# A change to a kernel

A Trainium2 kernel in raw Bass. Each change is traced through the code before it is run; then its result is given, and at the end why.

## The inputs

From the reference program:

~~~python
D_MODEL = 1024
BATCH = 1
SEQ = 512
DEPTH = 4
N_MIXERS = 3
N_MLA_LAYERS = (DEPTH + 2) // 3
N_SWA_LAYERS = (DEPTH + 1) // 3
N_FOX_LAYERS = DEPTH // 3
BLOCK = 128
NEG_INF = -1e30
RMS_EPS = 1e-6
LN_EPS = 1e-5
DEEPNORM_ALPHA = (2 * DEPTH) ** 0.25
DEEPNORM_BETA = (8 * DEPTH) ** -0.25
MLA_HEADS = 16
MLA_NOPE_DIM = 64
MLA_ROPE_DIM = 32
MLA_V_DIM = 64
MLA_Q_RANK = 384
MLA_KV_RANK = 256
ROPE_THETA = 10000.0
MLA_WIDTH = MLA_HEADS * MLA_V_DIM
MLA_IN = MLA_Q_RANK + MLA_KV_RANK + MLA_ROPE_DIM + MLA_WIDTH
SWA_Q_HEADS = 16
SWA_KV_HEADS = 4
SWA_GROUP = SWA_Q_HEADS // SWA_KV_HEADS
SWA_HEAD_DIM = 64
WINDOW = 128
SWA_WIDTH = SWA_Q_HEADS * SWA_HEAD_DIM
SWA_KV_WIDTH = SWA_KV_HEADS * SWA_HEAD_DIM
SWA_IN = 2 * SWA_WIDTH + 2 * SWA_KV_WIDTH
FOX_HEADS = 16
FOX_HEAD_DIM = 64
FOX_WIDTH = FOX_HEADS * FOX_HEAD_DIM
FOX_IN = 4 * FOX_WIDTH + FOX_HEADS
DEPTH_2 = 1
HEAD_DIM = 64
MIX_WIDTH = D_MODEL
GROUP_WIDTH = MIX_WIDTH // 4
CONV_WIDTH = 3
IDX_HEADS = 8
def setup_inputs(seed=0):
    out = dict(first_inputs(seed))
    for name, value in second_inputs(seed + 1).items():
        if name != "x":
            out[name + "_2"] = value
    return out
def setup_inputs(seed=0):
    import zlib
    import numpy as np
    out = dict(_drawn_inputs(seed))
    spreads = {}
    factors = {'mla_q_norm': 8.0, 'mla_kv_norm': 8.0, 'swa_sinks': 7.72, 'g_ple_2': 23.548}
    for name, (base, spread) in spreads.items():
        noise = np.random.default_rng([zlib.crc32(name.encode()), seed]).standard_normal(out[name].shape)
        drawn = base * np.exp(spread * noise) if base else spread * noise
        out[name] = jnp.asarray(drawn.astype(out[name].dtype))
    for name, factor in factors.items():
        out[name] = (out[name] * factor).astype(out[name].dtype)
    return out
~~~

## The kernel

This version passes the check below. Parts that the changes do not touch are left out, as marked.

~~~python
from contextlib import ExitStack
import numpy as np
import concourse.bass as bass
from concourse import mybir
F32 = mybir.dt.float32
F32R = mybir.dt.float32r
I32 = mybir.dt.int32
ALU = mybir.AluOpType
ACT = mybir.ActivationFunctionType
P = 128
S = 512
T = S // P
# ... lines 13 to 19 left out
BIG = 1e32
HD = 64
# ... lines 22 to 35 left out
REL_L = 640
BUCKETS = 32
# ... lines 38 to 46 left out
def plan_units(w):
    units = []
    def tile(name, src, c0, n=P):
        units.append((name, KD, n, [(None, 0, n, reads(src, c0, c0 + n))], 0))
    def values(src, c0):
        for half in range(2):
            units.append(("v", KD // 2, 256, [(None, 0, 256, reads(src[half * 512:(half + 1) * 512, :], c0, c0 + 256))], 0))
# ... lines 54 to 56 left out
    def mla(j):
        w_in, wq, wkv = w["mla_w_in"][j], w["mla_w_q_up"][j], w["mla_w_kv_up"][j]
        for i in range(5):
            tile("c", w_in, i * P)
        units.append(("krope", KD, P, [(None, 0, QH, reads(w_in, QR + KVR - HD, QR + KVR + ROPE))], 1))
        def gate(i):
            tile("gate", w_in, QR + KVR + ROPE + i * P)
        def queries(h):
            units.append(("q_up", QR // P, 2 * P,
                          [(None, i * P, QH, reads(wq, (h + i) * QH, (h + i + 1) * QH)) for i in range(2)], 1))
        for i in MLA_GATES[0]:
            gate(i)
        for g in range(HEADS // GROUP):
            queries(GROUP * g)
            for i in MLA_GATES[1].get(g, ()):
                gate(i)
            loads = []
            for k in range(KVR // P):
                src = wkv[k * P:(k + 1) * P, g * 512:(g + 1) * 512].rearrange("p (h c) -> p h c", c=2 * HD)
                loads += [(k, 0, 256, src[:, :, 0:HD]), (k, 256, 256, src[:, :, HD:2 * HD])]
            units.append(("kv_up", KVR // P, 512, loads, 0))
            queries(GROUP * g + 2)
        rows("out", w["mla_w_out"][j], KD)
    mla(0)
# ... lines 81 to 83 left out
    values(swa, D + 256)
# ... lines 85 to 91 left out
    for g in range(4):
        for i in range(2):
            tile("q", fox, (2 * g + i) * P)
            tile("k", fox, D + (2 * g + i) * P)
            if i == 0:
                values(fox, 2 * D + 256 * g)
# ... lines 98 to 100 left out
    mla(1)
# ... lines 102 to 113 left out
    for base in (dq, cq):
        for i in range(2):
            tile("q", w_in, base + i * P)
            tile("k", w_in, base + 256 + i * P)
            if i == 0:
                values(w_in, base + 512)
# ... lines 120 to 128 left out
def build(nc, w, consts, out):
    units = plan_units(w)
    ctx = ExitStack()
    with ctx:
# ... lines 133 to 140 left out
        V = sb("V", [P, T, 256])
        VV = [V, sb("V_odd", [P, T, 256])]
        G = sb("G", [P, 8, S])
        PB = sb("PB", [P, 4096])
        misc = sb("misc", [P, 1152])
# ... lines 146 to 165 left out
        rel_t = sb("rel_t", [BUCKETS + 1, 8])
        scratch = nc.dram_tensor("rel_scratch", [8, P, REL_L], F32, kind="Internal").ap()
# ... lines 168 to 174 left out
        SB = [PB[:, 0:1280], PB[:, 1280:2560]]
        PT = PB[:, 2560:3840]
        vec = [PB[:, 0:1024], PB[:, 1024:2048]]
        YT = PB[:, 2048:3072]
        HT = PB[:, 3072:4096]
# ... lines 180 to 202 left out
        xt_hi, xt_lo = sem("xt_hi"), sem("xt_lo")
# ... lines 204 to 207 left out
        win_in, tri_in, pool_in, p_in, rel_in, onehot_in, rel_dma = (
            sem(n) for n in ("win_in", "tri_in", "pool_in", "p_in", "rel_in", "onehot_in", "rel_dma"))
# ... lines 210 to 213 left out
        own = sem("own")
# ... lines 215 to 225 left out
        class Count:
            def __init__(self):
# ... lines 228 to 233 left out
                self.xt = 0
# ... lines 235 to 246 left out
            n_fix += 2 * unit[4]
            fix_at.append(n_fix)
        def view(t, u, ring):
            _, nk, ncol, _, _ = units[u]
            return t[:, u % ring, 0:nk * ncol].rearrange("p (k n) -> p k n", k=nk)
        def groups_stored(eng, n):
            for b in range(2):
                if (n + 1 - b) // 2:
                    eng.wait_ge(bank_free[b], (n + 1 - b) // 2)
        class Head:
            def __init__(self, q, k, rows, vb, v, keys, scale, bias, dst, gate=None, sink=None, sel=False, packed=0):
                self.q, self.k, self.rows, self.vb, self.v, self.keys, self.scale = q, k, rows, VV[vb], v, keys, scale
                self.bias, self.dst, self.gate, self.sink, self.sel, self.p0 = bias, dst, gate, sink, sel, packed
                self.window = keys is WINDOW_KEYS
                self.at = [sum(keys[:t]) for t in range(T)]
                self.pn = [256, 256, 256, 128] if self.window else [512, 384, 256, 128]
                self.pt = [0, self.pn[0], self.pn[0] + self.pn[1] + 128, self.pn[0] + self.pn[1]]
            def score(self, b, t):
                return SB[b][:, self.at[t]:self.at[t] + self.keys[t]]
            def tiles(self, j):
                return range(j, min(j + 2, T) if self.window else T)
        def causal(h):
            return lambda t: zmask[:, S - CAUSAL_KEYS[t]:S]
        def o_mla(i):
            return (OTh, OTl, 5 + i) if i < 3 else (XTh, XTl, i)
        def mla_heads():
            return [Head(i % 4, 4 + i % 4, QH, i // 4 % 2, i % 4 * HD, CAUSAL_KEYS, MLA_SCALE, causal(i),
                         (*o_mla(i // 2), HD * (i % 2)), gate=i // 2) for i in range(HEADS)]
        def swa_heads():
            return [Head(i % 4, 4 + i // 4, HD, 0, i // 4 * HD, WINDOW_KEYS, SCALE,
                         lambda t, i=i: misc[:, 256 + 256 * (i % 2) + (128 if t == 0 else 0):512 + 256 * (i % 2)],
                         (OTh, OTl, i // 2, HD * (i % 2)), gate=i // 2, sink=i)
                    for i in range(HEADS)]
        def fox_heads():
            return [Head(i % 4, 4 + i % 4, HD + 2, i // 4 % 2, i % 4 * HD, CAUSAL_KEYS, SCALE, causal(i),
                         (OTh, OTl, i // 2, HD * (i % 2)), gate=i // 2) for i in range(HEADS)]
        def rel_heads():
            return [Head(i % 4, 4 + i % 4, HD, i // 4, i % 4 * HD, CAUSAL_KEYS, SCALE,
                         lambda t, h=(i + 4) % 8: G[:, h, S - CAUSAL_KEYS[t]:S],
                         (OTh, OTl, (6, 4)[i // 4] + i % 4 // 2, HD * (i % 2)), sel=i >= 4) for i in range(8)]
        SEL = [None, misc[:, 0:256], misc[:, 256:640], misc[:, 640:1152]]
        WORK = SEL
        RELU = [PB[:, 896:1408], PB[:, 1408:1920]]
        CONV_A, CONV_H, CONV_Y = PB[:, 1920:2432], PB[:, 2446:2960], PB[:, 2976:3488]
        POOL_B = [PB[:, 1920:2448], PB[:, 2448:2976], PB[:, 2976:3504]]
        POOL_W = [PB[:, 3840 + P * c:3840 + P * (c + 1)] for c in range(2)]
# ... lines 293 to 299 stand in the diff
        Y3 = V[:, :, :].rearrange("p a b -> p (a b)")
        V2 = V[:, :, :].rearrange("p (c a) b -> p c (a b)", c=2)
        ff_dst = [(QKh, QKl, m) if m < 8 else (OTh, OTl, m - 8) for m in range(KF_A)]
        ff_dst += [(QKh, QKl, m) for m in range(KF - KF_A)]
        CONSTANTS = [(zmask[:, :], consts["zmask"]),
                     (sink[:, :], w["swa_sinks"][0].partition_broadcast(P)),
                     (bf[:, :], w["fox_b_f"]), (pool_s[:, :], w["pool_scale_2"]), (rel_t[0:BUCKETS, :], w["rel_bias_2"]),
                     (conv_w[:, :, :], w["conv_w_2"]), (qg[:, :, 0:3], w["mla_q_norm"]), (qg[:, :, 3:5], w["mla_kv_norm"])]
        N_CST = 16 * len(CONSTANTS)
        @block.tensor
        def _(pe):
            c = Count()
            def three(o, ah, al, bh, bl, first, last):
                nc.tensor.matmul(o, ah, bh, start=first, stop=False, skip_group_check=True)
                nc.tensor.matmul(o, ah, bl, start=False, stop=False, skip_group_check=True)
                return nc.tensor.matmul(o, al, bh, start=False, stop=last, skip_group_check=True)
            def unit(name):
                assert units[c.u][0] == name, (name, units[c.u][0])
                pe.wait_ge(lo_done, c.u + 1)
                h, l = view(w_hi, c.u, RING), view(w_lo, c.u, RING)
                c.u += 1
                return h, l
            def begin():
                if c.g >= 2:
                    pe.wait_ge(bank_free[c.g % 2], c.g // 2)
                return bank[PROJ + c.g % 2]
            def end(mm):
                mm.then_inc(grp, 1)
                c.g += 1
            def released():
                gone.append((grp, c.g))
            def tile(name, n0=0, src=(XTh, XTl)):
                h, l = unit(name)
                o = begin()
                nk, m = h.shape[1], h.shape[2]
                for k in range(nk):
                    mm = three(o[0:m, 0:S - n0], h[:, k, :], l[:, k, :], src[0][:, k, n0:S], src[1][:, k, n0:S],
                               k == 0, k == nk - 1)
                end(mm)
                released()
            ready, ready_v = {}, {}
            def head_tile(name, *heads):
                tile(name)
                for h in heads:
                    ready[c.head + h] = c.g
            def values(head=0):
                parts = [unit("v"), unit("v")]
                for half in range(2):
                    o = begin()
                    for t in (2 * half, 2 * half + 1):
                        ts = slice(t * P, (t + 1) * P)
                        for k in range(KD):
                            h, l = parts[k // 4]
                            mm = three(o[:, 256 * (t % 2):256 * (t % 2) + 256], XTh[:, k, ts], XTl[:, k, ts],
                                       h[:, k % 4, :], l[:, k % 4, :], k == 0, k == KD - 1)
                    end(mm)
                released()
                released()
                ready_v[c.head + head] = c.g
# ... lines 359 to 420 left out
            def out_rows(name, n, src, first=True, last=True, turned=None, lag=1):
# ... lines 422 to 445 left out
                pe.wait_ge(xt_lo, c.xt)
            def turn_tile(t, src, ready=None):
# ... lines 448 to 452 left out
                for half in range(2):
# ... lines 454 to 458 left out
                    c.xt += 1
            def of(*tiles):
                return lambda k, ts: (tiles[0][:, k, ts], tiles[1][:, k, ts])
            def mla(j):
# ... lines 463 to 467 left out
                for t in range(T):
                    for n, (lo, hi) in enumerate(((0, 3), (3, 5))):
                        for k in range(lo, hi):
                            mm = nc.tensor.matmul(o[:, T * n + t:T * n + t + 1],
                                                  PB[:, S * k + t * P:S * k + (t + 1) * P], ones[:, 0:1],
# ... lines 473 to 488 left out
                    for i in range(2):
                        o = begin()
                        for k in range(3):
                            mm = three(o[:, :], h[:, k, i * P:(i + 1) * P], l[:, k, i * P:(i + 1) * P],
                                       OTh[:, k, :], OTl[:, k, :], k == 0, k == 2)
                        end(mm)
                    released()
                    ready[c.head + h0] = c.g
                def keys_values(h0):
                    h, l = unit("kv_up")
                    for pair in range(2):
                        o = begin()
                        for k in range(2):
                            mm = three(o[:, :], h[:, k, pair * P:(pair + 1) * P], l[:, k, pair * P:(pair + 1) * P],
                                       OTh[:, 3 + k, :], OTl[:, 3 + k, :], k == 0, k == 1)
                        end(mm)
                    for half in range(2):
                        o = begin()
                        for t in (2 * half, 2 * half + 1):
                            ts = slice(t * P, (t + 1) * P)
                            for k in range(2):
                                mm = three(o[:, 256 * (t % 2):256 * (t % 2) + 256], OTh[:, 3 + k, ts], OTl[:, 3 + k, ts],
                                           h[:, k, 256:512], l[:, k, 256:512], k == 0, k == 1)
                        end(mm)
                    released()
                    ready[c.head + h0] = ready_v[c.head + h0] = c.g
                def between(i):
                    g, step = i // GROUP + 1, i % GROUP
                    if g == GROUP:
                        return
                    if step == 0:
                        queries(GROUP * g)
                    if step < len(MLA_GATES[1].get(g, ())):
                        tile("gate")
                    if step == 2:
                        keys_values(GROUP * g)
                    if step == 3:
                        queries(GROUP * g + 2)
                queries(0)
                keys_values(0)
                queries(2)
                pe.wait_ge(kr_done, 6 * (j + 1))
                attention(mla_heads(), between)
                out_rows("out", KD, lambda k, ts: tuple(part[:, o_mla(k)[2], ts] for part in o_mla(k)[:2]), turned=(lambda t: HT) if j else (lambda t: x_tok[:, t, :]),
                         lag=2 if j else 1)
            pe.wait_ge(ident_in, 16)
# ... lines 535 to 540 stand in the diff
            for n in range(2):
# ... lines 542 to 551 stand in the diff
                        head_tile("q", i + GROUP, i + GROUP + 1)
                    else:
                        tile("gate")
            for i in range(GROUP):
                between(i - GROUP)
            attention(swa_heads(), between)
            out_rows("out", KD, of(OTh, OTl), turned=lambda t: x_tok[:, t, :])
            tile("f")
            o = begin()
            pe.wait_ge(fx, 1)
            for t in range(T):
                mm = nc.tensor.transpose(o[:, HEADS * t:HEADS * (t + 1)], FL[:, t * P:(t + 1) * P], ident[0:HEADS, 0:HEADS])
            end(mm)
            o = begin()
            groups_stored(pe, c.g)
            pe.wait_ge(tri_in, 16)
            for t in range(T):
                mm = nc.tensor.matmul(o[0:HEADS, t * P:S], FT[:, t, :], TRI[:, 0:S - t * P], start=(t == 0), stop=(t == T - 1),
                                      skip_group_check=True)
            end(mm)
            def between(i):
                if i < HEADS - GROUP:
                    h, step = i + GROUP, i % GROUP
                    if step % 2 == 0:
                        head_tile("q", h, h + 1)
                        head_tile("k", h, h + 1)
                    elif step == 1:
                        values(h - 1)
                    else:
                        tile("gate")
                        tile("gate")
            for i in range(GROUP):
                between(i - GROUP)
            attention(fox_heads(), between)
            out_rows("out", KD, of(OTh, OTl), turned=lambda t: x_tok[:, t, :])
            mla(1)
            tile("ik")
            h, l = unit("iw")
            o = begin()
            for t in range(1, T):
                for k in range(KD):
                    ts = slice(t * P, (t + 1) * P)
                    mm = three(o[:, IDX_HEADS * (t - 1):IDX_HEADS * t], XTh[:, k, ts], XTl[:, k, ts],
                               h[:, k, :], l[:, k, :], k == 0, k == KD - 1)
            end(mm)
            released()
# ... lines 598 to 621 left out
            def between(i):
                if i < GROUP:
# ... lines 624 to 627 left out
                    elif step == 1:
                        values(h - 1)
# ... lines 630 to 643 left out
            for cc in range(2):
                o = begin()
                pe.wait_ge(p_in, 16)
                for t in range(T):
                    mm = nc.tensor.transpose(o[:, t * P:(t + 1) * P], misc[:, 256 * t + cc * P:256 * t + (cc + 1) * P], ident[:, :])
# ... lines 649 to 678 left out
        def _(sp):
            sp.dma_start(ident[:, :], consts["ident"]).then_inc(ident_in, 16)
# ... lines 681 to 699 left out
        def _(act):
# ... lines 701 to 713 left out
            def advance(n=1):
                for _ in range(n):
                    if not c.early:
                        split(c.u + LEAD)
                    c.early = False
                    c.u += 1
# ... lines 720 to 733 left out
            def pair(slot):
                o = group()
                hi(QKh[0:HD, slot, :], o[0:HD, :])
                hi(QKh[0:HD, slot + 1, :], o[HD:P, :])
# ... lines 738 to 745 left out
            def values(half, vb=0):
                o = group()
                stored(nc.scalar.activation(VV[vb][:, 2 * half:2 * half + 2, :], o[:, :].rearrange("p (t n) -> p t n", t=2), ACT.Copy))
            def value_units(vb=0):
                advance()
                for half in range(2):
                    values(half, vb)
                advance()
# ... lines 754 to 804 left out
            def turned_tile(t):
                ts = slice(t * P, (t + 1) * P)
                for half in range(2):
                    act.wait_ge(xt_done, c.xt + 1)
                    c.xt += 1
# ... lines 810 to 812 left out
            def layer_tail():
                advance(KD - LEAD)
# ... lines 815 to 819 left out
                advance(LEAD)
                turned_tile(T - 1)
            def deviation(parts, ready=None):
                if ready:
                    act.wait_ge(*ready)
                for lo, n, src, scale, e in parts:
                    ins = nc.scalar.activation(dev[:, c.dev % 4, lo:lo + n], src, ACT.Sqrt, bias=eps[:, e:e + 1], scale=scale)
                ins.then_inc(dev_done, 1)
                c.dev += 1
            def rms(src):
                act.wait_ge(dev_done, c.dev)
                nc.scalar.activation(G[:, 0:2, :].rearrange("p a b -> p (a b)"), src, ACT.Square, accum_out=sqs[:, 0:1])\
                    .then_inc(own, 1)
                c.own += 1
                deviation([(0, 1, sqs[:, 0:1], 1.0 / D, 0)], (own, c.own))
            def x_squares(t):
                act.wait_ge(x_new, c.sq + 1)
                c.sq += 1
                rms(x_tok[:, t, :])
            def y_squares(t, last_saved):
                if last_saved and t == T - 1:
                    act.wait_ge(y_sum, 1)
                    src = YT
                else:
                    act.wait_ge(y_done, c.tile + 1)
                    src = banks[:, 2 * t:2 * t + 2, :].rearrange("p a b -> p (a b)")
                c.tile += 1
                rms(src)
            def ln_deviation():
                c.ln += 1
                deviation([(0, 1, mv[:, 1:2], 1.0, 1)], (ln_var, c.ln))
            def normed_tail(n, y=True, last_saved=False):
                advance(n - LEAD)
                for t in range(T + 2):
                    if t < T:
                        if y:
                            y_squares(t, last_saved)
                        else:
                            ln_deviation()
                    if 0 < t <= T:
                        x_squares(t - 1)
                    if t == T + 1:
                        advance(LEAD)
                    if t >= 2:
                        turned_tile(t - 2)
                if not y:
                    c.tile += T
            def mla(j):
# ... lines 868 to 875 stand in the diff
                rotary(group(), 4, nope=False)
                for s in range(3):
                    if s == 0:
                        act.wait_ge(g_hi, c.hi)
                    nc.scalar.activation(QKh[HD:QH, 5 + s, :], QKh[HD:QH, 4, :].bitcast(F32), ACT.Copy).then_inc(kr_done, 1)
                o = group()
                deviation([(0, T, o[:, 0:T], 1.0 / QR, 0), (T, T, o[:, T:2 * T], 1.0 / KVR, 0)])
                for i in MLA_GATES[0][:2]:
                    advance()
                    gate(i)
                c.g += 2
                for i in range(5):
                    act.wait_ge(c_tmp, 5 * j + i + 1)
                    nc.scalar.activation(OTh[:, i, :], G[:, i, :], ACT.Copy).then_inc(c_hi, 1)
                advance()
                gate(MLA_GATES[0][2])
                act.wait_ge(c_lo, 5 * (j + 1))
                advance()
                gate(MLA_GATES[0][3])
                def queries(h):
                    slots_free(h - 3)
                    advance()
                    for i in range(2):
                        rotary(group(), (h + i) % GROUP)
                def keys_values(h):
                    slots_free(h - 1)
                    advance()
                    for p2 in range(2):
                        pair(4 + 2 * p2)
                    for half in range(2):
                        values(half, h // GROUP % 2)
                def between(i):
                    g, step = i // GROUP + 1, i % GROUP
                    if g == GROUP:
                        return
                    if step == 0:
                        queries(GROUP * g)
                    gates = MLA_GATES[1].get(g, ())
                    if step < len(gates):
                        advance()
                        gate(gates[step])
                    if step == 2:
                        keys_values(GROUP * g)
                    if step == 3:
                        queries(GROUP * g + 2)
                queries(0)
                keys_values(0)
                queries(2)
                attention(mla_heads(), between)
                vectors(3 * j, w["ln_g"][3 * j], w["ln_b"][3 * j], *([w["g_mix_pre_2"][0]] if j else []))
                if j:
                    normed_tail(KD, y=False)
                else:
                    layer_tail()
            for t in range(T):
                turned_tile(t)
# ... lines 932 to 951 stand in the diff
                        slots_free(i + 1)
                        pair((i + GROUP) % GROUP)
                    else:
                        gate((i + GROUP) // 2)
            for i in range(GROUP):
                between(i - GROUP)
# ... lines 958 to 963 stand in the diff
            advance()
            o = group()
            act.wait_ge(cst, N_CST)
            stored(nc.scalar.activation(FZ, o[0:HEADS, :], ACT.Identity, bias=bf[:, 0:1]))
            groups_stored(act, c.g)
            nc.scalar.activation(FA, FZ, ACT.Abs).then_inc(own, 1)
            act.wait_ge(own, c.own + 1)
            nc.scalar.activation(FE, FA, ACT.Exp, scale=-1.0).then_inc(own, 1)
            act.wait_ge(own, c.own + 2)
            nc.scalar.activation(FA, FE, ACT.Ln, bias=1.0).then_inc(own, 1)
            c.own += 3
            o = group()
            stored(nc.scalar.activation(FT, o[:, 0:T * HEADS].rearrange("p (t h) -> p t h", t=T), ACT.Copy))
            o = group()
            hi(OTh[0:HEADS, 7, :], o[0:HEADS, :], scale=1.0 / SCALE)
            hi(OTh[0:HEADS, 6, :], o[0:HEADS, :], scale=-1.0 / SCALE)
            def gate_rows(g, p):
                h, n = GROUP * g + 2 * p, 2 if g else GROUP
                for dst, src in ((QKh[64:65, 2 * p:2 * p + n, :], OTh[h:h + n, 7, :]),
                                 (QKl[64:65, 2 * p:2 * p + n, :], OTl[h:h + n, 7, :]),
                                 (QKh[65:66, 4 + 2 * p:4 + 2 * p + n, :], OTh[h:h + n, 6, :]),
                                 (QKl[65:66, 4 + 2 * p:4 + 2 * p + n, :], OTl[h:h + n, 6, :])):
                    act.dma_start(dst.bitcast(F32), src.bitcast(F32)).then_inc(aug_in[p], 16)
            groups_stored(act, c.g)
            act.wait_ge(fx_m, 2)
            act.wait_ge(g_hi, c.hi)
            gate_rows(0, 0)
            for dst, src in ((QKh, OTh[32:36, 7, :]), (QKl, OTl[32:36, 7, :])):
                act.dma_start(dst[65:66, 0:4, :].bitcast(F32), src.bitcast(F32)).then_inc(aug_in[0], 16)
                act.dma_start(dst[64:65, 4:8, :].bitcast(F32), src.bitcast(F32)).then_inc(aug_in[0], 16)
            def between(i):
                if i < HEADS - GROUP:
                    h, step = i + GROUP, i % GROUP
                    if step % 2 == 0:
                        slots_free(i + 1)
                        if i >= 0:
                            gate_rows(h // GROUP, step // 2)
                        for slot in (step, 4 + step):
                            advance()
                            pair(slot)
                    elif step == 1:
                        value_units(h // GROUP % 2)
                    else:
                        for n in (h // 2 - 1, h // 2):
                            advance()
                            gate(n)
# ... lines 1010 to 1014 left out
            mla(1)
            act.wait_ge(xt_lo, c.xt)
            act.dma_start(V2, consts["counts"]).then_inc(pool_in, 16)
            nc.scalar.activation(PB[:, 3840:4096], zmask[:, 0:256], ACT.Copy).then_inc(own, 1)
# ... lines 1019 to 1023 left out
            for h in range(8):
                src = scratch[h].rearrange("q l -> (q l)")[P - 1:P - 1 + P * (REL_L - 1)]
                act.dma_start(G[:, h, :], src.rearrange("(q l) -> q l", l=REL_L - 1)[:, 0:S]).then_inc(rel_in, 16)
            advance()
            hi(QKh[:, 4, :], group()[:, :])
            advance()
            stored(nc.scalar.activation(iw_t[:, :, :], group()[:, 0:3 * IDX_HEADS].rearrange("p (t h) -> p t h", t=3), ACT.Copy))
            for i in range(4):
                advance()
# ... lines 1033 to 1042 left out
            for cc in range(2):
                advance()
                stored(nc.scalar.activation(CONV_A, group()[:, :], ACT.Copy))
                advance()
                c.g += 1
                advance()
                c.g += 1
                from_tmp(OTh[:, cc, :])
            for cc in range(2):
                advance()
# ... lines 1053 to 1057 left out
            def between(i):
                if i < GROUP:
                    h, step = i + GROUP, i % GROUP
                    if step % 2 == 0:
                        slots_free(i + 1)
                        for slot in (step, 4 + step):
                            advance()
                            pair(slot)
                    elif step == 1:
                        value_units(h // GROUP % 2)
# ... lines 1068 to 1071 left out
            act.dma_start(misc[:, 0:D].rearrange("p (t n) -> p t n", t=T),
                          w["p_2"][0, 0].rearrange("(t p) n -> p t n", p=P)).then_inc(p_in, 16)
            normed_tail(KD)
            for lo, hi_m in ((0, KF_A), (KF_A, KF)):
                for m in range(lo, hi_m):
                    advance()
                    stored(nc.scalar.activation(SG[m % 2], group()[:, :], ACT.Silu))
                    advance()
# ... lines 1080 to 1082 left out
                if lo == 0:
                    advance(hi_m)
# ... lines 1085 to 1091 left out
            advance(KD + 2)
# ... lines 1093 to 1098 left out
        def _(dve):
# ... lines 1100 to 1114 left out
            def pair(slot):
                o = group()
                lo(QKl[0:HD, slot, :], o[0:HD, :], QKh[0:HD, slot, :])
                stored(lo(QKl[0:HD, slot + 1, :], o[HD:P, :], QKh[0:HD, slot + 1, :]))
# ... lines 1119 to 1121 left out
            def rotate(i):
                o = group()
                ra, rb = ROT[i][:, 0:S], ROT[i][:, S:2 * S]
                nc.vector.tensor_tensor(ra, o[HD:QH, :], misc[HD:QH, 0:S], ALU.mult)
                link(nc.vector.tensor_tensor(rb, o[QH:P, :], misc[QH:P, 0:S], ALU.mult))
# ... lines 1127 to 1142 left out
            def attention(heads, between=None):
                a0 = c.head
                def maxima(i):
# ... lines 1146 to 1149 left out
                    if hd.window:
                        slope = 2.0 ** (-8.0 * (hd.sink + 1) / HEADS)
                        link(nc.vector.tensor_scalar(misc[:, 256 + 256 * (i % 2):512 + 256 * (i % 2)], misc[:, 0:256],
# ... lines 1153 to 1214 left out
            def low(t):
                ts = slice(t * P, (t + 1) * P)
                for half in range(2):
                    dve.wait_ge(xt_hi, c.xt + 1)
                    c.xt += 1
                    ks = slice(4 * half, 4 * half + 4)
                    nc.vector.tensor_tensor(XTl[:, ks, ts], bank[2 * t + half][:, :].rearrange("p (k n) -> p k n", k=4),
                                            XTh[:, ks, ts].bitcast(F32), ALU.subtract).then_inc(xt_lo, 1)
# ... lines 1223 to 1242 left out
            def ln_tail(i):
                xt0[0] = c.xt
# ... lines 1245 to 1266 left out
            def rms_tail(n, last_saved=False):
                xt0[0] = c.xt
# ... lines 1269 to 1284 left out
            def mla(j):
# ... lines 1286 to 1297 left out
                for i in MLA_GATES[0][:2]:
                    gate(i)
                for i0, n in ((0, 3), (3, 2)):
                    o = group()
                    for i in range(i0, i0 + n):
                        ins = nc.vector.scalar_tensor_tensor(G[:, i, :], G[:, i, :], qg[:, j, i:i + 1], o[:, :],
                                                             ALU.mult, ALU.mult)
                        ins.then_inc(c_tmp, 1)
                    dve.wait_ge(c_tmp, 5 * j + i0 + n)
                    stored(nc.vector.memset(nt[:, :], 0.0))
                for i in range(5):
                    dve.wait_ge(c_hi, 5 * j + i + 1)
                    nc.vector.tensor_tensor(OTl[:, i, :], G[:, i, :], OTh[:, i, :].bitcast(F32), ALU.subtract).then_inc(c_lo, 1)
                for i in MLA_GATES[0][2:]:
                    gate(i)
                def queries(h):
                    slots_free(h - 3)
                    groups_stored(dve, c.g)
                    outs = [rotate(0), rotate(1)]
                    for i in range(2):
                        rotated(*outs[i], (h + i) % GROUP)
                def keys_values(h):
                    slots_free(h - 1)
                    for p2 in range(2):
                        pair(4 + 2 * p2)
                    c.g += 2
                def between(i):
                    g, step = i // GROUP + 1, i % GROUP
                    if g == GROUP:
                        return
                    if step == 0:
                        queries(GROUP * g)
                    gates = MLA_GATES[1].get(g, ())
                    if step < len(gates):
                        gate(gates[step])
                    if step == 2:
                        keys_values(GROUP * g)
                    if step == 3:
                        queries(GROUP * g + 2)
                queries(0)
                keys_values(0)
                queries(2)
                attention(mla_heads(), between)
                ln_tail(3 * j)
            for t in range(T):
                low(t)
# ... lines 1344 to 1354 stand in the diff
                    if i % 2 == 0:
                        slots_free(i + 1)
                        pair((i + GROUP) % GROUP)
                    else:
                        gate((i + GROUP) // 2)
            for i in range(GROUP):
                between(i - GROUP)
            attention(swa_heads(), between)
            ln_tail(1)
            c.g += 1
            nc.vector.memset(OTh[32:64, 7, :].bitcast(F32), 1.0).then_inc(fx_m, 1)
            nc.vector.memset(OTl[32:64, 7, :].bitcast(F32), 0.0).then_inc(fx_m, 1)
            dve.wait_ge(own, 3)
            nc.vector.scalar_tensor_tensor(FL, FZ, 0.0, FA, ALU.min, ALU.subtract).then_inc(fx, 1)
            c.g += 1
            o = group()
            c.hi += 2
            dve.wait_ge(g_hi, c.hi)
            for ch, s in ((7, 1.0 / SCALE), (6, -1.0 / SCALE)):
                ins = nc.vector.scalar_tensor_tensor(OTl[0:HEADS, ch, :], o[0:HEADS, :], s, OTh[0:HEADS, ch, :].bitcast(F32),
                                                     ALU.mult, ALU.subtract)
            stored(ins)
            def between(i):
                if i < HEADS - GROUP:
                    step = i % GROUP
                    if step % 2 == 0:
                        slots_free(i + 1)
                        for slot in (step, 4 + step):
                            pair(slot)
                    elif step == 1:
                        c.g += 2
                    else:
                        gate((i + GROUP) // 2 - 1)
                        gate((i + GROUP) // 2)
            for i in range(GROUP):
                between(i - GROUP)
            attention(fox_heads(), between)
            ln_tail(2)
            mla(1)
            o = group()
            stored(lo(QKl[:, 4, :], o[:, :], QKh[:, 4, :]))
            c.g += 1
            for i in range(4):
                o = group()
                stored(lo(QKl[:, i, 0:S - P], o[:, 0:S - P], QKh[:, i, 0:S - P]))
            groups_stored(dve, c.g)
# ... lines 1401 to 1421 left out
            nc.vector.memset(PB[:, 2446:2448], 0.0)
# ... lines 1423 to 1467 left out
            def between(i):
                if i < GROUP:
                    step = i % GROUP
                    if step % 2 == 0:
                        slots_free(i + 1)
                        for slot in (step, 4 + step):
                            pair(slot)
                            top(3)
                    elif step == 1:
                        c.g += 2
                        top(4)
                    if i == GROUP - 2:
                        top(48)
                        link(nc.vector.tensor_scalar(misc[:, :], misc[:, :], TAKEN / 2, NEG, ALU.is_gt, ALU.mult))
                    elif i >= 0:
                        top(3)
            for i in range(GROUP):
                between(i - GROUP)
            attention(rel_heads(), between)
            rms_tail(4)
            for lo_m, hi_m in ((0, KF_A), (KF_A, KF)):
                for m in range(lo_m, hi_m):
                    c.g += 1
                    o = group()
                    groups_stored(dve, c.g - 1)
                    h, l, ch = ff_dst[m]
                    nc.vector.tensor_tensor(otmp[:, :], o[:, :], SG[m % 2], ALU.mult).then_inc(g_tmp, 1)
                    stored(lo(l[:, ch, :], otmp[:, :], h[:, ch, :]))
            dve.wait_ge(y3, 2)
            rms_tail(5, last_saved=True)
            for cc in range(2):
                o = group()
                stored(lo(QKl[:, cc, :], o[:, :], QKh[:, cc, :]))
            for t in range(T):
                dve.wait_ge(ple_sg, t + 1)
                if t:
                    dve.wait_ge(fin, t)
                dve.wait_ge(y_done, c.tile + min(2 * t + 3, 2 * T))
                for half in range(2):
                    hs = slice(half * S, half * S + S)
                    ins = nc.vector.tensor_tensor(YT[:, hs], bank[2 * t + half][:, :], G[:, 2 * t + half, :], ALU.mult)
                link(ins)
                nc.vector.tensor_tensor(x_tok[:, t, :], x_tok[:, t, :], YT, ALU.add).then_inc(fin, 1)
        @block.gpsimd
        def _(pool):
            for dst, src in CONSTANTS:
                pool.dma_start(dst, src).then_inc(cst, 16)
            pool.memset(eps[:, 0:1], RMS_EPS)
            pool.memset(eps[:, 1:2], LN_EPS)
# ... lines 1517 to 1523 stand in the diff
                    _, nk, ncol, _, _ = units[u]
                    pool.wait_ge(raw_in[u % RAW], raw_at[u])
                    v = w_raw[:, u % RAW, 0:nk * ncol].rearrange("p (a n) -> p a n", n=P)
                    pool.tensor_copy(v[:, :, QH:QH + 16], v[:, :, HD + 16:QH]).then_inc(fixed, 1)
                    pool.tensor_copy(v[:, :, QH + 16:P], v[:, :, HD:HD + 16]).then_inc(fixed, 1)
            pool.wait_ge(pool_cst, 2)
            fix(0)
            for u in range(NU):
                fix(u + 1)
                pool.wait_ge(hi_done, u + 1)
                pool.tensor_tensor(view(w_lo, u, RING), view(w_raw, u, RAW), view(w_hi, u, RING).bitcast(F32),
                                   ALU.subtract).then_inc(lo_done, 1)
_INS = ["x", "ln_g", "ln_b", "mla_w_in", "mla_q_norm", "mla_w_q_up", "mla_kv_norm", "mla_w_kv_up", "mla_w_out",
        "swa_w_in", "swa_sinks", "swa_w_out", "fox_w_in", "fox_b_f", "fox_w_out", "p_2", "rel_bias_2", "g_mix_pre_2",
        "w_in_2", "conv_w_2", "pool_w_2", "pool_scale_2", "w_out_2", "g_mix_post_2", "g_ffn_pre_2", "w_gate_up_2",
        "w_down_2", "g_ffn_post_2", "g_ple_2", "w_ple_gate_2", "w_ple_proj_2"]
def tables():
    f = np.float32
    q, k = np.arange(P)[:, None], np.arange(P)[None, :]
    zmask = np.zeros((P, S), f)
    zmask[:, S - P:] = np.where(k <= q, f(0), f(NEG))
    tri = np.ones((P, S), f)
    tri[:, 0:P] = (k >= q).astype(f)
    inv = f(10000.0) ** (-np.arange(0, ROPE, 2, dtype=f) / f(ROPE))
    ang = (np.arange(S, dtype=f)[:, None] * inv[None, :]).T.astype(f)
    cos, sin = np.cos(ang).astype(f), np.sin(ang).astype(f)
    rope = np.concatenate([cos, cos, -sin, sin])
    dist = q + P - np.arange(2 * P)[None, :]
    window = np.where((dist >= 0) & (dist < P), dist, BIG).astype(f)
    counts = np.zeros((P, 2, S), f)
    for i, n in enumerate((2, 4, 8, 16)):
        counts[HD * (i % 2):HD * (i % 2) + HD, i // 2, :] = f(1) / np.minimum(np.arange(S) + 1, n).astype(f)
    d = S - 1 - np.arange(REL_L)
    exact = BUCKETS // 2
    large = exact + (np.log(np.maximum(d, 1).astype(f) / f(exact)) / f(np.log(P / exact)) * f(BUCKETS - exact)).astype(np.int32)
    bucket = np.where(d < exact, np.maximum(d, 0), np.minimum(large, BUCKETS - 1))
    onehot = np.zeros((BUCKETS + 1, REL_L), f)
    onehot[bucket[d >= 0], np.nonzero(d >= 0)[0]] = 1.0
    onehot[BUCKETS, d < 0] = NEG
    return {"ident": np.eye(P, dtype=f), "zmask": zmask, "tri": tri, "rope": rope, "window": window, "counts": counts,
            "onehot": onehot}
def kernel(**inputs):
    cols = {n: np.asarray(inputs[n]) for n in ("mla_q_norm", "mla_kv_norm", "fox_b_f", "pool_scale_2", "rel_bias_2", "conv_w_2")}
    inputs = dict(inputs)
    inputs["mla_q_norm"] = cols["mla_q_norm"].reshape(2, 3, P).transpose(2, 0, 1)
    inputs["mla_kv_norm"] = cols["mla_kv_norm"].reshape(2, 2, P).transpose(2, 0, 1)
# ... lines 1570 to 1576 left out
    arrays, w, consts = {}, {}, {}
    for group, names in ((w, {n: inputs[n] for n in _INS}), (consts, tables())):
# ... lines 1579 to 1583 left out
    build(nc, w, consts, out)
    r = _run(nc, [arrays], core_ids=[0])
    return r.results[0]["out_dram"]
~~~

## The check

Each version is built for the chip and then run in the instruction-level simulator with its race detector on. The run must end, and the outputs must be finite and agree with the reference within bounds. A version can fail by a data race, a semaphore race, a deadlock, NaN or inf, wrong values, a read of memory that it has not written, or a refusal by the build. The simulator fills memory that was never written with NaN and refuses most reads of bytes that still belong to an earlier tile. The race detector takes semaphore waits and drains, with what follows from them, as order. Queue order serves between TensorE's matmuls and transposes, except in the row-tile case below; on another engine it does not order a compute instruction's write after an earlier compute instruction's read, whatever the distance. It also counts as data races, when nothing orders them, two engines on one PSUM bank and 32-partition quadrant, reads included; two matmuls from different row tiles of one tiling mode into one bank and quadrant; and two Pool instructions in which different Q7 cores both read or both write the same 16 partitions, the cores being counted from each operand's start partition. A wait on an engine's compute instruction covers its earlier compute instructions. Most reads of SBUF or PSUM bytes last written under another tensor's name are refused, padding included.

## Change 1, to the kernel above

~~~diff
--- before.py
+++ after.py
@@ -293,7 +293,7 @@
         FZ, FA, FE, FL = (PB[0:HEADS, S * i:S * (i + 1)] for i in range(4))
         FT = PB[:, 2048:2048 + T * HEADS].rearrange("p (t h) -> p t h", t=T)
         TRI = PB[:, 3584:4096]
-        REL_1H, REL_V = PB[0:BUCKETS + 1, 3072:3712], PB[0:8, 2048:2688]
+        REL_1H, REL_V = VV[1][0:BUCKETS + 1, :, :].rearrange("p a b -> p (a b)")[:, 0:REL_L], VV[1][HD:HD + 8, :, :].rearrange("p a b -> p (a b)")[:, 0:REL_L]
         ROT = [misc[ROPE * i:ROPE * (i + 1), 0:2 * S] for i in range(2)]
         DIAG = PB[:, 2560:3584].rearrange("p (a n) -> p a n", n=P)
         SG = [PB[:, 0:512], PB[:, 512:1024]]
@@ -535,6 +535,10 @@
             for t in range(T):
                 turn_tile(t, lambda t: x_tok[:, t, :], (x_in[t], 16))
             pe.wait_ge(xt_lo, c.xt)
+            mla(0)
+            for i in range(2):
+                tile("k")
+            values()
             pe.wait_ge(onehot_in, 16)
             pe.wait_ge(cst, N_CST)
             pe.wait_ge(pool_cst, 2)
@@ -542,10 +546,6 @@
                 o = begin()
                 nn = 512 if n == 0 else REL_L - 512
                 end(nc.tensor.matmul(o[0:8, 0:nn], rel_t[:, :], REL_1H[:, n * 512:n * 512 + nn], start=True, stop=True))
-            mla(0)
-            for i in range(2):
-                tile("k")
-            values()
             def between(i):
                 if i < HEADS - GROUP:
                     if i % 2 == 0:
@@ -868,8 +868,6 @@
                 for i in range(5):
                     advance()
                     o = group()
-                    if i == 4 and j == 0:
-                        act.wait_ge(rel_dma, 16)
                     nc.scalar.activation(PB[:, S * i:S * (i + 1)], o[:, :], ACT.Square).then_inc(sq_done, 1)
                     stored(nc.scalar.activation(G[:, i, :], o[:, :], ACT.Copy))
                 advance()
@@ -932,20 +930,24 @@
             for u in range(LEAD):
                 split(u)
             act.wait_ge(pool_cst, 2)
+            mla(0)
+            act.wait_ge(xt_lo, c.xt)
+            act.dma_start(misc[:, 0:256], consts["window"]).then_inc(win_in, 16)
+            act.dma_start(REL_1H, consts["onehot"]).then_inc(onehot_in, 16)
+            for i in range(2):
+                advance()
+                pair(4 + 2 * i)
+            value_units()
             for n in range(2):
                 o = group()
                 nn = 512 if n == 0 else REL_L - 512
                 stored(nc.scalar.activation(REL_V[:, n * 512:n * 512 + nn], o[0:8, 0:nn], ACT.Copy, scale=1.0 / SCALE))
             groups_stored(act, c.g)
-            act.dma_start(scratch, REL_V[:, None, 0:REL_L].to_broadcast([8, P, REL_L])).then_inc(rel_dma, 16)
-            mla(0)
-            act.wait_ge(xt_lo, c.xt)
-            act.dma_start(misc[:, 0:256], consts["window"]).then_inc(win_in, 16)
-            for i in range(2):
-                advance()
-                pair(4 + 2 * i)
-            value_units()
+            def rel_rows(h):
+                act.dma_start(scratch[h:h + 1], REL_V[h:h + 1, None, 0:REL_L].to_broadcast([1, P, REL_L])).then_inc(rel_dma, 16)
             def between(i):
+                if i >= 0 and i % 2 == 1:
+                    rel_rows(i // 2)
                 if i < HEADS - GROUP:
                     advance()
                     if i % 2 == 0:
@@ -958,6 +960,7 @@
             attention(swa_heads(), between)
             vectors(1, w["ln_g"][1], w["ln_b"][1])
             layer_tail()
+            act.wait_ge(rel_dma, 16 * 8)
             act.wait_ge(xt_lo, c.xt)
             act.dma_start(misc[HD:P, 0:S], consts["rope"]).then_inc(rope_in[1], 16)
             act.dma_start(TRI, consts["tri"]).then_inc(tri_in, 16)
@@ -1344,11 +1347,10 @@
             dve.wait_ge(cst, N_CST)
             dve.wait_ge(ident_in, 16)
             nc.vector.tensor_scalar(nsink[:, :], sink[:, :], -1.0, None, ALU.mult)
-            c.g += 2
             mla(0)
             for i in range(2):
                 pair(4 + 2 * i)
-            c.g += 2
+            c.g += 4
             dve.wait_ge(win_in, 16)
             def between(i):
                 if i < HEADS - GROUP:
@@ -1517,7 +1519,6 @@
             pool.memset(ones[:, :], 1.0).then_inc(pool_cst, 1)
             pool.wait_ge(pool_cst, 1)
             pool.memset(rel_t[BUCKETS:BUCKETS + 1, :], 1.0).then_inc(pool_cst, 1)
-            pool.dma_start(REL_1H, consts["onehot"]).then_inc(onehot_in, 16)
             pool.dma_start(misc[HD:P, 0:S], consts["rope"]).then_inc(rope_in[0], 16)
             def fix(u):
                 if u < NU and units[u][4]:
~~~

### Trace

1. The hunks in order.
 - REL_1H moves from PB[0:33, 3072:3712] to V_odd partitions 0 to 32, columns 0:640. REL_V moves from PB[0:8, 2048:2688] to V_odd partitions 64 to 71.
 - PE: `mla(0)`, two `tile("k")` and `values()` now precede the waits on onehot_in, cst, pool_cst and the two rel matmuls.
 - ACT `mla`: the wait `rel_dma, 16` at i == 4 goes.
 - ACT main: `mla(0)`, window and onehot DMAs, pairs and values come first, then the two REL_V copies; eight `rel_rows` DMAs replace the single one.
 - ACT after the SWA `layer_tail`: a wait for rel_dma 128.
 - DVE: `c.g += 2` before `mla(0)` goes, and `c.g += 2` becomes `+= 4`.
 - Pool: the onehot DMA goes.

2. Do the three engines still count groups alike? The two rel groups move from indices 0 and 1 to after `values()`. On PE the order is mla(0), k, k, two value groups, two rel groups. On ACT it is mla(0), two `pair`, `value_units()` with two groups, two rel `group()`. On DVE it is mla(0), two `pair`, then `c.g += 4`. All three leave mla(0) at the same count n, reach n+6 and pick the same `bank[PROJ + c.g % 2]`. Each group has one `stored`: DVE for the pairs, ACT for the other four. The shift is two, so parity inside mla(0) is unchanged, and `ready`, the `grp` entries of `gone` and `groups_stored` are derived from c.g. The counts agree.

3. PE lost three waits ahead of mla(0). What did they cover? pool_cst 2 covered `ones`, read in mla as `ones[:,0:1]`, as well as rel_t row 32. The first `unit` in mla(0) does `pe.wait_ge(lo_done, c.u + 1)`. Pool raises lo_done only after `pool.wait_ge(pool_cst, 2)`, so `ones` is ordered before any PE read. cst covered rel_t on PE, and that wait still precedes the rel matmuls. DVE keeps its own `dve.wait_ge(cst, N_CST)` before mla(0), for zmask and qg. ident_in and `pe.wait_ge(xt_lo, c.xt)` stay ahead of mla(0), so the PROJ banks that the input turns used are evacuated before the first group.

4. Does the onehot DMA overwrite V_odd while mla(0) still reads it? `mla_heads` uses vb = i // 4 % 2, so heads 4 to 7 and 12 to 15 read V_odd. The DMA follows `act.wait_ge(xt_lo, c.xt)` on ACT. There c.xt is 8 from the input tiles plus 8 from `layer_tail`, 16 in all. xt_lo comes from DVE `low`-type subtractions, which need XTh and the PE turns, issued after the attention and the output projection. TensorE MATMULs start and complete in program order, as the Trainium skill's TensorE page states, so the value matmuls of head 15 are finished. ACT's own earlier writes to V_odd were stored and consumed by those matmuls. The inner lines of `ln_tail` are left out, but the same wait already guards the window DMA into misc. The overwrite is ordered.

5. Who uses V_odd during SWA? `swa_heads` passes vb 0 for all sixteen heads, and `value_units()` defaults to vb 0. Only the rel data lives in V_odd until fox. REL_1H (partitions 0 to 32) and REL_V (64 to 71) share columns but no partition.

6. Reads of REL_1H: PE waits `onehot_in, 16`, now incremented by the one ACT DMA alone. All 33 rows and 640 columns are filled; the matmuls take 0:512 and 512:640. K = 33 from partition 0 matches rel_t's 33 rows. The dtype is a question, since V_odd is not PB: both are declared by `sb` with no dtype, and the kernel already loads `consts["counts"]` into V from the ACT queue, so no cast arises. Bytes are written and read under V_odd's own name.

7. Can PE waiting on onehot_in hang? ACT issues the onehot DMA before its first SWA `pair`, after only xt_lo, which PE's mla(0) feeds. PE then produces the k and value groups without needing the rel result. `groups_stored(act, c.g)` needs DVE's pair stores, and DVE does those pairs before `win_in`, whose DMA ACT has already issued. No cycle forms.

8. REL_V: ACT copies PSUM partitions 0 to 7 into SBUF partitions 64 to 71, a shift of the kind `hi(QKh[0:HD, slot + 1, :], o[HD:P, :])` already makes. Each copy increments its bank's bank_free, and `groups_stored(act, c.g)` waits both banks to the full count, so both halves have landed before any `rel_rows`.

9. The eight DMAs: `i >= 0 and i % 2 == 1` gives h = 0 at i = 1, h = 3 at i = 7, h = 7 at i = 15. Is `between` called up to 15? ACT's attention body is left out, but mla's `if g == GROUP: return` is reached only for i from 12 to 15, and it serves the same call. The preloop values -4 to -1 are excluded, although -1 % 2 is 1. The total is 8 × 16 = 128, so the later wait can be met and only by all eight. Source [1, P, 640] and `scratch[h:h+1]` have equal shapes; the source repeats with step 0, while each destination element is named once.

10. Who depended on the old rel_dma wait? It kept `PB[:, S * i...]` at i = 4 off REL_V in PB 2048:2560; REL_V is no longer there. The scratch readers that fill G are ACT DMAs issued after mla(1), well behind the new `rel_dma` 128 wait on the same issuing engine.

11. Could fox overwrite V_odd before the row DMAs have read it? The first V_odd write is `value_units(h // GROUP % 2)` at i = 1, h = 5, after the wait for 128 on ACT. PE's REL_1H reads ended before the rel `group()` waits. Both are covered.

12. Window, rope and TRI: misc[:, 0:256] is still loaded after xt_lo, with rope_in[0] still issued by Pool. The Pool list loses only a DMA, and no Pool read of onehot remains.

13. No fault was found. The riskiest new access is the onehot DMA over V_odd after head 15, closed by `act.wait_ge(xt_lo, c.xt)`; next is fox's reuse of V_odd, closed by `act.wait_ge(rel_dma, 16 * 8)`. What remains open is the omitted lines, those of `attention`, `ln_tail` and `sb` among them. The forecast is that the version passes.

Verdict before the run: it passes the check (chance of passing: 90 in 100).

### Result

The version passed the check. It also gave the right result on a Trainium2 chip.

## Why change 1 passed

A near version failed with a semaphore race:

~~~text
SemaphoreRace: The program ends on core 0 but no engine of the core is ordered after these semaphore increments. Wait for each on core 0 before the program ends (a plain Pool drain also waits for Pool's own DMAs):
  semaphore $148 rel_dma: Activation (I-11056) (incremented it to 16)
~~~

From that version to this one:

~~~diff
--- before.py
+++ after.py
@@ -944,6 +944,9 @@
                 stored(nc.scalar.activation(REL_V[:, n * 512:n * 512 + nn], o[0:8, 0:nn], ACT.Copy, scale=1.0 / SCALE))
             groups_stored(act, c.g)
-            act.dma_start(scratch, REL_V[:, None, 0:REL_L].to_broadcast([8, P, REL_L])).then_inc(rel_dma, 16)
+            def rel_rows(h):
+                act.dma_start(scratch[h:h + 1], REL_V[h:h + 1, None, 0:REL_L].to_broadcast([1, P, REL_L])).then_inc(rel_dma, 16)
             def between(i):
+                if i >= 0 and i % 2 == 1:
+                    rel_rows(i // 2)
                 if i < HEADS - GROUP:
                     advance()
@@ -958,4 +961,5 @@
             vectors(1, w["ln_g"][1], w["ln_b"][1])
             layer_tail()
+            act.wait_ge(rel_dma, 16 * 8)
             act.wait_ge(xt_lo, c.xt)
             act.dma_start(misc[HD:P, 0:S], consts["rope"]).then_inc(rope_in[1], 16)
~~~

The move most easily breaks at the tail of the `rel_dma` writes. Change 1 removes `act.wait_ge(rel_dma, 16)` from `mla`, which in the kernel before it retired the single broadcast DMA.

In the new version `rel_rows` runs for i = 1, 3, ..., 15, so eight DMAs add 8 × 16 = 128. `act.wait_ge(rel_dma, 16 * 8)` after the SWA `layer_tail()` can be met only by all of them. It precedes ACT's first fox write to V_odd, `value_units(h // GROUP % 2)` at i = 1 with h = 5, and the ACT-issued DMAs that read `scratch` into G.

The near version keeps one broadcast DMA and has no wait on `rel_dma` in the lines that differ. Its message says Activation's increment to 16 is ordered before no engine when the program ends, which fits that one DMA. The rule about the program's end comes from the message. That a DMA's data has landed only at its full semaphore count comes from the Trainium skill's DMA page. Whether the near version also loses data (V_odd overwritten, or `scratch` read early) is not reported by its message, and no chip run of it is shown.

The trace in hindsight. The forecast was right. Steps 9 to 11 decided it: 128 recounts correctly, and the wait on it stands before both the reuse of V_odd and the reads of `scratch`. The trace argued that wait only from data; it did not ask whether every increment is waited for before the program ends, which is where the near version failed. Steps 4 and 9 rested on left-out lines of the LN tail and of ACT's `attention`, step 6 on the unseen `sb`; the pass in the check, and the right result on the chip, agree with those readings.

To carry over. When a change moves a DMA and drops the wait on its semaphore, find a new wait that covers its completion, or for Pool's own DMAs a plain Pool drain, before the source is overwritten, before the destination is read, and before the program ends.
